# Two mixed recurrent-attention layers ending in a top-4 expert MLP

A Trainium2 kernel in raw Bass, and a series of changes to it. Each change is traced through the code, then its result is given.

The kernel is written with one hand-synchronised program per engine queue, and all order between queues comes from semaphores. After two mixing layers and a router, tokens are sorted into `n_blocks` expert blocks of 128 rows, and each queue runs a software-pipelined `Fori` loop over those blocks. Per block, the sync queue loads six weight slots, Pool gathers the rows and broadcasts the biases `bgu` and `bdn`, and the tensor engine fills `ps` banks 0 to 3 (gate and up), 4 and 5 (down) and 6 and 7 (transposes). The vector engine forms `h_row` in `swiglu` and `y_row` in `outputs`, while the scalar engine computes sigmoids, copies transposes out and stores `y_row` to `y_slots`. Counting semaphores such as `y_done` (two per block) and `y_stored` (16 per block) keep single-buffered tiles from being overwritten early, and at the end Pool gathers the stored rows into `y_pick` for the weighted sum.

## The inputs

The reference program's inputs, by name, type and shape:

~~~text
x: float32 [1, 512, 1024]
mix_norm_pre: float32 [1, 1024]
mix_norm_post: float32 [1, 1024]
mlp_norm_pre: float32 [1, 1024]
mlp_norm_post: float32 [1, 1024]
w_in: float32 [1, 1024, 2560]
conv_w: float32 [1, 4, 512]
conv_b: float32 [1, 512]
w_rgate: float32 [1, 8, 64, 64]
b_rgate: float32 [1, 512]
w_igate: float32 [1, 8, 64, 64]
b_igate: float32 [1, 512]
lru_lambda: float32 [1, 512]
w_out: float32 [1, 1024, 1024]
w_ff_in: float32 [1, 1024, 4096]
w_ff_out: float32 [1, 4096, 1024]
c_2: float32 [1, 1024]
ada_w_2: float32 [1, 1024, 6144]
ada_b_2: float32 [1, 6144]
mix_pre_g_2: float32 [1, 1024]
mix_post_g_2: float32 [1, 1024]
ffn_pre_g_2: float32 [1, 1024]
ffn_post_g_2: float32 [1, 1024]
w_in_2: float32 [1, 1024, 2064]
w_alpha_2: float32 [1, 16, 256]
b_alpha_2: float32 [1, 256]
gla_norm_g_2: float32 [1, 128]
s5_lambda_re_2: float32 [1, 32, 64]
s5_lambda_im_2: float32 [1, 32, 64]
s5_log_dt_2: float32 [1, 32]
s5_b_re_2: float32 [1, 32, 64, 16]
s5_b_im_2: float32 [1, 32, 64, 16]
s5_c_re_2: float32 [1, 32, 16, 64]
s5_c_im_2: float32 [1, 32, 16, 64]
s5_d_2: float32 [1, 32, 16]
s5_glu_w_2: float32 [1, 512, 512]
s5_glu_b_2: float32 [1, 512]
w_out_2: float32 [1, 1024, 1024]
router_w_2: float32 [1, 1024, 32]
router_b_2: float32 [1, 32]
exp_w_gu_2: float32 [1, 32, 1024, 2048]
exp_b_gu_2: float32 [1, 32, 2048]
exp_w_down_2: float32 [1, 32, 1024, 1024]
exp_b_down_2: float32 [1, 32, 1024]
~~~

## The kernel

This version passes the check below. Parts that the changes do not touch are left out, as marked.

~~~python
import math
from contextlib import ExitStack
import numpy as np
import concourse.bass as bass
from concourse import mybir
F32 = mybir.dt.float32
I32 = mybir.dt.int32
U32 = mybir.dt.uint32
ALU = mybir.AluOpType
ACT = mybir.ActivationFunctionType
AX = mybir.AxisListType
P = 128
T = 512
NT = T // P
D = 1024
KD = D // P
EPS = 1e-6
HALF = 512
FF = 4 * D
NF = FF // P
HEADS, DH = 8, 64
NEG = -1.0e30
LRU_C = 8.0
CONV = 4
NL = 4
GH, GDK, GDV, CH = 4, 64, 128, 64
NCH = T // CH
TAU = 16.0
SG, SC, SS = 32, 16, 64
NQ = SG // 2
SL = 8
SNC = T // SL
NPOW = SL + 1
TWO_PI = 2.0 * math.pi
PI_A = 6.28125
PI_B = 0.0019350051879882812
PI_C = TWO_PI - PI_A - PI_B
ROUND = 12582912.0
PI_MAX = 3.1415925
NE, TOPK = 32, 4
SWI_ALPHA, SWI_LIMIT = 1.702, 7.0
MAX_EXTRA = (T * TOPK - 1) // P
MAX_BLOCKS = NE + MAX_EXTRA
SLOTS = (MAX_BLOCKS + 1) * P
DRING = 4
RING = 6
BLK = KD * HALF
SCR = 22336
VECS = [("mix_norm_pre", 8), ("mlp_norm_pre", 8), ("mix_pre_g_2", 8), ("ffn_pre_g_2", 8),
# ... lines 50 to 52 left out
NVEC = sum(n for _, n in VECS)
COL = {}
for _i, (_name, _n) in enumerate(VECS):
    COL[_name] = (sum(n for _, n in VECS[:_i]), _n)
N_SMALL = 16
N_S5 = 2 + 1 + SL
ST_SS, ST_R, ST_PS, ST_DEN, ST_MX = 0, 4, 8, 16, 32
ST_LAM, ST_MOD, ST_PG, ST_GR, ST_DEC = 64, 96, 112, 128, 160
ST_N = 192
def bank_plan():
    turns, plan, count = [0] * 8, {}, [0]
    def give(key, bank=None):
        if bank is None:
            bank, count[0] = count[0] % 8, count[0] + 1
        plan[key] = (bank, turns[bank])
        turns[bank] += 1
    def norm(s):
        return [("norm", s, i, h) for i in range(NT) for h in range(2)]
# ... lines 71 to 97 left out
def weight_plan():
    return ([("w_in", c) for c in (3, 4, 0, 1, 2)] + [("ada", c) for c in range(12)]
            + [("w_out", c) for c in range(2)] + [("ff_in", c) for c in range(8)]
            + [("ff_out", c) for c in range(8)]
            + [("w_in_2", c) for c in (0, 3, 1, 2)] + [("s5", c) for c in range(3)]
            + [("s5_glu", 0)] + [("w_out_2", c) for c in range(2)])
def program(nc, a, out):
# ... lines 105 to 107 left out
    with ExitStack() as ctx:
        def sb(name, shape, dt=F32):
            return ctx.enter_context(nc.sbuf_tensor(name, shape, dt))
        def scratch(name, shape, dt=F32):
            return nc.dram_tensor(name, shape, dt, kind="Internal").ap()
        sems = {}
        def S(name):
            if name not in sems:
                sems[name] = ctx.enter_context(nc.semaphore(name))
            return sems[name]
# ... lines 118 to 146 left out
        def view(at, *shape, of=scr):
            ap = of[:, at:at + math.prod(shape)]
            if len(shape) == 1:
                return ap
            names = "abcd"[:len(shape)]
            return ap.rearrange(f"p ({' '.join(names)}) -> p {' '.join(names)}",
                                **dict(zip(names, shape)))
        def col(name, k=0, n=1):
            return cols[:, COL[name][0] + k:COL[name][0] + k + n]
        def over(ap, axis, n):
            ap = ap.unsqueeze(axis)
            shape = list(ap.shape)
            shape[axis] = n
            return ap.broadcast_to(shape)
        def slot(s):
            return ring[:, s * BLK:(s + 1) * BLK] if s < DRING else scr[:, (s - DRING) * BLK:(s - DRING + 1) * BLK]
# ... lines 163 to 224 left out
        ps = ctx.enter_context(nc.psum_tensor("ps", [P, 8, HALF], F32))
        bank_full = [S(f"bank_full{b}") for b in range(8)]
        bank_copied = [S(f"bank_copied{b}") for b in range(8)]
        def full(eng, key):
            b, turn_no = plan[key]
            eng.wait_ge(bank_full[b], turn_no + 1)
            return ps[:, b, :]
        def copied(eng, key):
            b, turn_no = plan[key]
            eng.wait_ge(bank_copied[b], turn_no + 1)
        def out_of(key, ins):
            ins.then_inc(bank_copied[plan[key][0]], 1)
        def lam(n):
            return st[:, ST_LAM + NL * n:ST_LAM + NL * (n + 1)]
        def stepper(eng, name):
            n = [0]
            def step(ins):
                n[0] += 1
                ins.then_inc(S(name), 1)
                eng.wait_ge(S(name), n[0])
            return step
        block = ctx.enter_context(nc.Block())
        @block.sync
        def _(sp):
            for i in range(NT):
                sp.dma_start(x_res[:, i, :], a["x"][0, i * P:(i + 1) * P, :]).then_inc(S("x_in"), 16)
            def source(name, c):
                if name == "ff_out":
                    return a["w_ff_out"][0, c * HALF:(c + 1) * HALF, :].rearrange("(k p) n -> p k n", p=P)
                w = {"ada": "ada_w_2", "ff_in": "w_ff_in", "s5_glu": "s5_glu_w_2"}.get(name, name)
                at = c * HALF + (16 if (name, c) == ("w_in_2", 3) else 0)
                return a[w][0, :, at:at + HALF].rearrange("(k p) n -> p k n", p=P)
# ... lines 257 to 261 left out
            def block_free(n):
                name, c = blocks[n]
                if name == "ada" and c < 11:
                    sp.wait_ge(S("ada_used"), c + 1)
                elif name == "ada":
                    full(sp, "ada")
                elif name == "ff_out" and c < 7:
                    sp.wait_ge(S("ff_out_used"), c + 1)
                elif name == "ff_out":
                    full(sp, ("f2", NT - 1, 1))
                else:
                    full(sp, last_job[name](c))
# ... lines 274 to 286 left out
            def expert_blocks(e, b):
                for j in range(RING):
                    if not isinstance(b, int):
                        if j < 4:
                            sp.wait_ge(S("gu_full"), 4 * b + j - 3)
                        else:
                            sp.wait_ge(S("dn_full"), 2 * b + j - 5)
                    w = a["exp_w_gu_2"] if j < 4 else a["exp_w_down_2"]
                    at = (j % 2) * D + (j // 2) * HALF if j < 4 else (j - 4) * HALF
                    src = w[0, bass.ds(e, 1), :, at:at + HALF].rearrange("o (k p) n -> p (o k) n", p=P)
                    sp.dma_start(slot(j).rearrange("p (k n) -> p k n", k=KD), src).then_inc(S(f"part_in{j}"), 16)
# ... lines 298 to 301 left out
            sp.wait_ge(S("blocks_known"), 1)
            n_blocks = NE + sp.value_load(blk_e[0:1, 63:64], min_val=0, max_val=MAX_EXTRA)
            with sp.Fori(1, n_blocks) as b:
                e = sp.value_load(blk_e[0:1, bass.ds(b, 1)], min_val=0, max_val=NE - 1)
                expert_blocks(e, b)
# ... lines 307 to 311 left out
        def _(pool):
# ... lines 313 to 315 left out
                                         base=0, pattern=[[-1, P]], channel_multiplier=1))
            step(nc.gpsimd.memset(ones[:], 1.0))
            step(nc.gpsimd.memset(before[:], 1.0))
            step(nc.gpsimd.affine_select(out=before[:], in_=before[:], compare_op=ALU.is_gt, fill=0.0,
                                         base=0, pattern=[[1, P]], channel_multiplier=-1))
            step(nc.gpsimd.memset(eps[:], EPS))
            step(nc.gpsimd.memset(mask_f, 1.0))
            step(nc.gpsimd.affine_select(out=mask_f, in_=mask_f, compare_op=ALU.is_ge, fill=0.0,
                                         base=0, pattern=[[0, NT], [1, P]], channel_multiplier=-1))
            step(nc.gpsimd.memset(mask_f[0:CH, :, CH:P], 0.0))
            step(nc.gpsimd.iota(dist, pattern=[[-P, NT], [-1, P]], base=(NT - 1) * P, channel_multiplier=1))
            step(nc.gpsimd.iota(step_i, pattern=[[1, SNC]], base=0, channel_multiplier=0))
            step(nc.gpsimd.iota(tok_id[:], pattern=[[P, NT]], base=0, channel_multiplier=1))
            step(nc.gpsimd.memset(zero, 0.0))
            step(nc.gpsimd.memset(chunk_go[:], 1.0))
            nc.gpsimd.memset(chunk_go[:, ::CH], 0.0).then_inc(S("constants"), 1)
            pool.wait_ge(S("constants"), 1)
            pool.dma_start(slot_token.rearrange("(b s) o -> b (s o)", s=P), zero[0:MAX_BLOCKS + 1, 0:P].bitcast(I32))\
                .then_inc(S("slots_cleared"), 16)
            pool.dma_start(y_slots[NE * P:, :].rearrange("(s b) (h d) -> s (b h) d", s=P, h=2),
                           over(zero, 1, 2 * (SLOTS // P - NE))).then_inc(S("slots_cleared"), 16)
            pool.wait_ge(S("slots_cleared"), 32)
            pool.wait_ge(S("slots_known"), 1)
            for n in range(NT * TOPK):
                pool.indirect_dma_start(slot_token[:, :], bass.IndirectOffsetOnAxis(posi[:, n:n + 1], 0),
                                        tok_id[:, n // TOPK:n // TOPK + 1], None).then_inc(S("slots_filled"), 16)
            pool.wait_ge(S("slots_filled"), 16 * NT * TOPK)
            pool.wait_ge(S("xs_stored"), 16 * NT)
            pool.wait_ge(S("blocks_known"), 1)
            def gather(b):
                pool.dma_start(slot_idx[:], slot_token[bass.ds(b * P, P), :]).then_inc(S("idx_in"), 16)
                pool.wait_ge(S("idx_in"), 16 * b + 16)
                if not isinstance(b, int):
                    pool.wait_ge(S("xgT_full"), b)
                pool.sem_inc(S("gather_clear"), 1)
                pool.indirect_dma_start(xg, None, xs_dram[:, :], bass.IndirectOffsetOnAxis(slot_idx[:, 0:1], 0))\
                    .then_inc(S("xg_in"), 16)
                pool.wait_ge(S("xg_in"), 16 * b + 16)
            def gate_bias(e, b):
                pool.dma_start(bgu_row[0:1, :], a["exp_b_gu_2"][0, bass.ds(e, 1), :]).then_inc(S("bgu_in"), 16)
                pool.wait_ge(S("bgu_in"), 16 * b + 16)
                if not isinstance(b, int):
                    pool.wait_ge(S("gu_copied"), 4 * b)
                pool.sem_inc(S("gate_bias_clear"), 1)
                nc.gpsimd.partition_broadcast(bgu, bgu_row[0:1, :], P).then_inc(S("bgu_ready"), 1)
                pool.wait_ge(S("bgu_ready"), b + 1)
            def down_bias(e, b):
                pool.dma_start(bdn_row[0:1, :], a["exp_b_down_2"][0, bass.ds(e, 1), :]).then_inc(S("bdn_in"), 16)
                pool.wait_ge(S("bdn_in"), 16 * b + 16)
                pool.wait_ge(S("y_done"), 2 * b)
                pool.sem_inc(S("down_bias_clear"), 1)
                nc.gpsimd.partition_broadcast(bdn, bdn_row[0:1, :], P).then_inc(S("bdn_ready"), 1)
                pool.wait_ge(S("bdn_ready"), b + 1)
            n_blocks = NE + pool.value_load(blk_e[0:1, 63:64], min_val=0, max_val=MAX_EXTRA)
            def expert(b):
                return pool.value_load(blk_e[0:1, bass.ds(b, 1)], min_val=0, max_val=NE - 1)
            gather(0)
            gate_bias(0, 0)
            with pool.Fori(1, n_blocks) as b:
                gather(b)
                gate_bias(expert(b), b)
                down_bias(expert(b - 1), b - 1)
            gather(n_blocks)
            down_bias(expert(n_blocks - 1), n_blocks - 1)
            pool.wait_ge(S("y_stored"), 16 * n_blocks)
            pool.sem_inc(S("pick_clear"), 1)
            for n in range(NT * TOPK):
                pool.indirect_dma_start(y_pick[n], None, y_slots[:, :],
                                        bass.IndirectOffsetOnAxis(posi[:, n:n + 1], 0)).then_inc(S(f"y_in{n // TOPK}"), 16)
            for i in range(NT):
                pool.wait_ge(S(f"y_in{i}"), 16 * TOPK)
        @block.scalar
        def _(act):
            step = stepper(act, "act_step")
            af = nc.scalar.activation
            small = [(cols[:], a["cols"]), (par, a["s5_par"]), (b_r, a["s5_b_re"]), (b_i, a["s5_b_im"]),
                     (c_r, a["s5_c_re"]), (c_i, a["s5_c_im"]), (s5_d[:], a["s5_d"]), (w_gate[:, 0], a["w_rgate"]),
                     (w_gate[:, 1], a["w_igate"]), (w_alpha[:], a["w_alpha_2"][0]),
                     (gla_g[:], a["gla_norm_g_2"][0].partition_broadcast(P)),
                     (router_w[:], a["router_w_2"][0].rearrange("(k p) n -> p k n", p=P)),
                     (router_b[:], a["router_b_2"][0].partition_broadcast(P)),
                     (post_g[:, 0, :], a["mix_norm_post"][0].partition_broadcast(P)),
                     (post_g[:, 1, :], a["mlp_norm_post"][0].partition_broadcast(P)),
                     (w_a16[:], a["w_in_2"][0, :, 1536:1552].rearrange("(k p) n -> p k n", p=P))]
            assert len(small) == N_SMALL
            for dst, src in small:
                act.dma_start(dst, src).then_inc(S("small_in"), 16)
            def squares(s, dst, sem_name, count):
                for i in range(NT):
                    act.wait_ge(S(sem_name), count(i))
                    if i:
                        act.wait_ge(S(f"norm{s}_sum"), i)
                    af(dst, x_res[:, i, :], ACT.Square, accum_out=st[:, ST_SS + i:ST_SS + i + 1])\
                        .then_inc(S(f"norm{s}_sum"), 1)
                act.wait_ge(S(f"norm{s}_sum"), NT)
                af(st[:, ST_R:ST_R + NT], st[:, ST_SS:ST_SS + NT], ACT.Sqrt, scale=1.0 / D, bias=eps[:, 0:1])\
                    .then_inc(S(f"norm{s}_root"), 1)
            act.wait_ge(S("constants"), 1)
            squares(1, junk, "x_in", lambda i: 16 * NT)
            act.wait_ge(S("small_in"), 16 * N_SMALL)
            af(silu_c[:], col("c_2", 0, KD), ACT.Silu).then_inc(S("silu_c"), 1)
            act.wait_ge(S("att_count"), 1)
            af(att_bias[:], cnt_t, ACT.Ln).then_inc(S("att_log"), 1)
            af(s5_s[:, 0, :], par[:, 0, :], ACT.Exp).then_inc(S("s5_dt"), 1)
            act.wait_ge(S("s5_pow"), 1)
            step(af(pw_l, pw_l, ACT.Exp))
            step(af(pw_i, pw_th, ACT.Sin))
            af(pw_r, pw_t, ACT.Sin).then_inc(S("s5_sin"), 1)
            act.wait_ge(S("s5_ang"), 1)
            af(turn[:, 1], ang_r, ACT.Sin).then_inc(S("s5_turn"), 1)
            act.wait_ge(S("s5_ang"), 2)
            af(turn[:, 0], ang_r, ACT.Sin).then_inc(S("s5_turn"), 1)
            act.wait_ge(S("s5_turn"), 3)
            act.dma_start(turn_dram, turn.rearrange("p a b c -> p (a b c)")).then_inc(S("turn_stored"), 16)
            for n in range(BLK // HALF):
# ... lines 431 to 498 left out
            def post_squares(s, key):
                for n in range(2):
                    for i in range(NT):
                        bank = full(act, key(i, n))
                        c = ST_PS + NT * n + i
                        if c > ST_PS:
                            act.wait_ge(S(f"post{s}_sum"), NT * n + i)
                        af(post_tmp[:, 0, :], bank, ACT.Square, accum_out=st[:, c:c + 1])\
                            .then_inc(S(f"post{s}_sum"), 1)
                act.wait_ge(S(f"post{s}_both"), 1)
                af(st[:, ST_R:ST_R + NT], st[:, ST_R:ST_R + NT], ACT.Sqrt, scale=1.0 / D, bias=eps[:, 0:1])\
                    .then_inc(S(f"post{s}_root"), 1)
# ... lines 511 to 545 left out
                    bank = full(act, ("go", i, par_))
                    for hh in range(2):
                        c = ST_GR + 4 * i + 2 * par_ + hh
                        step(af(a16[:, 0:GDV], bank[:, hh * GDV:(hh + 1) * GDV], ACT.Square,
                                accum_out=st[:, c:c + 1]))
                r = st[:, ST_GR + 4 * i:ST_GR + 4 * i + 4]
                af(r, r, ACT.Sqrt, scale=1.0 / GDV, bias=eps[:, 0:1]).then_inc(S("gla_root"), 1)
            for i in range(NT):
                out_of(("gt", i), af(actT[:, 0:4, i * P:(i + 1) * P],
                                     full(act, ("gt", i)).rearrange("p (m n) -> p m n", m=4), ACT.Copy))
            for par_ in range(2):
                for q8 in range(2):
                    bank = full(act, ("Y", par_, q8))
                    dst = s5_y.rearrange("p (q r) c -> p q r c", r=2)[:, q8 * 8:(q8 + 1) * 8, par_, :]
                    out_of(("Y", par_, q8), af(dst, bank.rearrange("p (q c) -> p q c", q=8), ACT.Copy))
            for par_ in range(2):
                for q8 in range(2):
                    copied(act, ("Y", par_, q8))
            yd = y_dram.rearrange("(g h) (j c) -> j h g c", h=SC, j=SL)
            for j in range(SL):
                act.dma_start(yd[j], s5_y[j * SC:(j + 1) * SC, :, :]).then_inc(S("y5_stored"), 16)
            act.wait_ge(S("y5_stored"), 16 * SL)
            act.dma_start(yT, y_dram.rearrange("(m p) n -> p m n", p=P)).then_inc(S("y5_in"), 16)
            act.wait_ge(S("y5_in"), 16)
            for m in range(4):
                af(yT[:, m, :], yT[:, m, :], ACT.Gelu_apprx_tanh).then_inc(S("y5_gelu"), 1)
            for m in range(4):
                bank = full(act, ("glu", m))
                if m >= 2:
                    act.wait_ge(S("s5_out"), m - 1)
                out_of(("glu", m), af(sig[:, m % 2, :], bank, ACT.Sigmoid, bias=col("s5_glu_b_2", m)))
            post_squares(3, lambda i, n: ("wo", 2, i, n))
            squares(4, junk4, "x_mix2", lambda i: i + 1)
            for i in range(NT):
                act.wait_ge(S("xn4_ready"), i + 1)
                act.dma_start(xs_dram[i * P:(i + 1) * P, :], xs[:, i, :]).then_inc(S("xs_stored"), 16)
            act.wait_ge(S("top_diff"), 1)
            af(gate[:], gate[:], ACT.Exp).then_inc(S("top_exp"), 1)
            act.wait_ge(S("blocks_known"), 1)
            n_blocks = NE + act.value_load(blk_e[0:1, 63:64], min_val=0, max_val=MAX_EXTRA)
            def input_out(b):
                act.wait_ge(S("xgT_full"), b + 1)
                for k in range(KD):
                    ins = af(xgT[:, k, :], ps[:, 6 + k // 4, (k % 4) * P:(k % 4 + 1) * P], ACT.Identity,
                             scale=st[:, ST_MOD + 8 + k:ST_MOD + 9 + k], bias=col("ada_b_2", 3 * KD + k))
                ins.then_inc(S("xgT_ready"), 1)
            def gates(b):
                for hf in range(2):
                    act.wait_ge(S("sw_gate"), 2 * b + hf + 1)
                    act.wait_ge(S("sw_done"), 2 * b + hf)
                    af(sw_s, sw_g, ACT.Sigmoid, scale=SWI_ALPHA).then_inc(S("sw_sig"), 1)
            def hidden_out(b):
                act.wait_ge(S("hT_full"), b + 1)
                for half in range(2):
                    ins = af(hT[:, 4 * half:4 * half + 4, :], ps[:, 6 + half, :].rearrange("p (k s) -> p k s", k=4),
                             ACT.Copy)
                ins.then_inc(S("hT_ready"), 1)
            def store(b):
                act.wait_ge(S("y_done"), 2 * b + 2)
                act.dma_start(y_slots[bass.ds(b * P, P), :], y_row).then_inc(S("y_stored"), 16)
            input_out(0)
            gates(0)
            input_out(1)
            hidden_out(0)
            with act.Fori(1, n_blocks) as b:
                gates(b)
                input_out(b + 1)
                store(b - 1)
                hidden_out(b)
            store(n_blocks - 1)
            for i in range(NT):
                act.wait_ge(S("ff_ready"), i + 1)
                r = st[:, ST_SS + i:ST_SS + i + 1]
                step(af(junk4, ff[:, i, :], ACT.Square, accum_out=r))
                af(r, r, ACT.Sqrt, scale=1.0 / D, bias=eps[:, 0:1]).then_inc(S("ff_root"), 1)
            act.wait_ge(S("ff_root"), NT)
        @block.vector
        def _(dve):
            step = stepper(dve, "dve_step")
            tt, ts, stt = nc.vector.tensor_tensor, nc.vector.tensor_scalar, nc.vector.scalar_tensor_tensor
            cp, scan = nc.vector.tensor_copy, nc.vector.tensor_tensor_scan
            dve.wait_ge(S("constants"), 1)
            step(cp(gla_mask[:], mask_f))
            step(cp(step_f, step_i))
            def norm(s, gain, shift=None):
                r = st[:, ST_R:ST_R + NT]
                dve.wait_ge(S(f"norm{s}_root"), 1)
                step(nc.vector.reciprocal(r, r))
                def rows(i):
                    if s < 4 and i >= 2:
                        full(dve, ("norm", s, i - 2, 1))
                    dst = xs[:, i, :] if s == 4 else xn[:, i % 2, :]
                    ts(dst, x_res[:, i, :], r[:, i:i + 1], None, ALU.mult).then_inc(S(f"xn{s}_ready"), 1)
                def transposed(i):
                    for h in range(2):
                        key = ("norm", s, i, h)
                        bank = full(dve, key).rearrange("p (k n) -> p k n", n=P)
                        dst = actT[:, 4 * h:4 * h + 4, i * P:(i + 1) * P]
                        out_of(key, tt(dst, bank, over(gain[:, 4 * h:4 * h + 4], 2, P), ALU.mult))
                        if shift is not None:
                            copied(dve, key)
                            tt(dst, dst, over(shift[:, 4 * h:4 * h + 4], 2, P), ALU.add)\
                                .then_inc(S(f"norm{s}_half"), 1)
                rows(0)
                for i in range(1, NT):
                    rows(i)
                    transposed(i - 1)
                transposed(NT - 1)
            dve.wait_ge(S("small_in"), 16 * N_SMALL)
            norm(1, col("mix_norm_pre", 0, KD))
# ... lines 656 to 667 left out
            def reduced(dst, src, k, quarter):
                step(ts(k, src, 1.0 / TWO_PI, 0.25 * quarter, ALU.mult, ALU.add))
                step(ts(k, k, ROUND, None, ALU.add))
                step(ts(k, k, -ROUND, None, ALU.add))
                step(stt(dst, k, -PI_A, src, ALU.mult, ALU.add))
                step(stt(dst, k, -PI_B, dst, ALU.mult, ALU.add))
                step(stt(dst, k, -PI_C, dst, ALU.mult, ALU.add))
                if quarter:
                    step(ts(dst, dst, 0.5 * math.pi, None, ALU.add))
                return ts(dst, dst, PI_MAX, -PI_MAX, ALU.min, ALU.max)
# ... lines 678 to 966 left out
            bank = full(dve, "rk")
            step(cp(rank.rearrange("p i e -> p (i e)"), bank[:, 0:NT * NE]))
            out_of("rk", cp(cnt_e, bank[:, NT * NE:(NT + 1) * NE]))
            copied(dve, "rk")
            step(ts(ov, cnt_e, float(P), None, ALU.is_gt))
            step(stt(ov, cnt_e, float(2 * P), ov, ALU.is_gt, ALU.add))
            step(stt(ov, cnt_e, float(3 * P), ov, ALU.is_gt, ALU.add))
            step(scan(ov_in, ones[:, 0:NE], ov, 0.0, ALU.mult, ALU.add))
            step(tt(base_hi, ov_in, ov, ALU.subtract))
            step(ts(base_hi, base_hi, float(NE - 1), float(P), ALU.add, ALU.mult))
            step(stt(base_d, e_f, float(P), base_hi, ALU.mult, ALU.subtract))
            step(ts(pos, rank, float(P), None, ALU.is_lt))
            step(tt(pos, pos, over(base_d, 1, NT), ALU.mult))
            step(tt(pos, pos, over(base_hi, 1, NT), ALU.add))
            step(tt(pos, pos, rank, ALU.add))
            for i in range(NT):
                step(tt(prod[:, i], pick[:, i], over(pos[:, i, :], 1, TOPK), ALU.mult))
            step(nc.vector.tensor_reduce(posf, prod.rearrange("p i k e -> p (i k) e"), AX.X, ALU.add))
            cp(posi[:], posf).then_inc(S("slots_known"), 1)
            step(tt(le_f[0:1], over(ov_in[0:1], 1, MAX_EXTRA + 1), over(step_f[0:1, 0:MAX_EXTRA + 1], 2, NE), ALU.is_le))
            step(nc.vector.tensor_reduce(blk_f[0:1, 0:MAX_EXTRA + 1], le_f[0:1], AX.X, ALU.add))
            step(ts(blk_f[0:1, 0:MAX_EXTRA + 1], blk_f[0:1, 0:MAX_EXTRA + 1], float(NE - 1), None, ALU.min))
            step(cp(blk_e[0:1, 0:NE], e_f[0:1]))
            step(cp(blk_e[0:1, NE:NE + MAX_EXTRA + 1], blk_f[0:1, 0:MAX_EXTRA + 1]))
            dve.wait_ge(S("top_exp"), 1)
            step(nc.vector.tensor_reduce(gsum, gate[:], AX.X, ALU.add))
            step(nc.vector.reciprocal(gsum, gsum))
            step(tt(gate[:], gate[:], over(gsum, 2, TOPK), ALU.mult))
            cp(blk_e[0:1, 63:64], ov_in[0:1, NE - 1:NE]).then_inc(S("blocks_known"), 1)
            dve.wait_ge(S("blocks_known"), 1)
            n_blocks = NE + dve.value_load(blk_e[0:1, 63:64], min_val=0, max_val=MAX_EXTRA)
            def swiglu(b):
                dve.wait_ge(S("bgu_ready"), b + 1)
                for hf in range(2):
                    half = slice(hf * HALF, (hf + 1) * HALF)
                    dve.wait_ge(S("gu_full"), 4 * b + 2 * hf + 1)
                    tt(sw_t, ps[:, 2 * hf, :], bgu[:, half], ALU.add).then_inc(S("gu_copied"), 1)
                    dve.wait_ge(S("gu_copied"), 4 * b + 2 * hf + 1)
                    ts(sw_g, sw_t, SWI_LIMIT, None, ALU.min).then_inc(S("sw_gate"), 1)
                    dve.wait_ge(S("gu_full"), 4 * b + 2 * hf + 2)
                    tt(sw_u, ps[:, 2 * hf + 1, :], bgu[:, D + hf * HALF:D + (hf + 1) * HALF], ALU.add)\
                        .then_inc(S("gu_copied"), 1)
                    dve.wait_ge(S("gu_copied"), 4 * b + 2 * hf + 2)
                    ts(sw_u, sw_u, SWI_LIMIT, -SWI_LIMIT, ALU.min, ALU.max).then_inc(S("sw_clip"), 1)
                    dve.wait_ge(S("sw_clip"), 2 * b + hf + 1)
                    dve.wait_ge(S("sw_gate"), 2 * b + hf + 1)
                    stt(sw_p, sw_u, 1.0, sw_g, ALU.add, ALU.mult).then_inc(S("sw_up"), 1)
                    dve.wait_ge(S("sw_up"), 2 * b + hf + 1)
                    dve.wait_ge(S("sw_sig"), 2 * b + hf + 1)
                    dve.wait_ge(S("hT_full"), b)
                    tt(h_row[:, half], sw_p, sw_s, ALU.mult).then_inc(S("sw_done"), 1)
            def outputs(b):
                dve.wait_ge(S("bdn_ready"), b + 1)
                dve.wait_ge(S("y_stored"), 16 * b)
                for n in range(2):
                    half = slice(n * HALF, (n + 1) * HALF)
                    dve.wait_ge(S("dn_full"), 2 * b + n + 1)
                    tt(y_row[:, half], ps[:, 4 + n, :], bdn[:, half], ALU.add).then_inc(S("y_done"), 1)
            swiglu(0)
            with dve.Fori(1, n_blocks) as b:
                swiglu(b)
                outputs(b - 1)
            outputs(n_blocks - 1)
            for i in range(NT):
                dve.wait_ge(S(f"y_in{i}"), 16 * TOPK)
                step(ts(ff[:, i, :], y_pick[TOPK * i], gate[:, i, 0:1], None, ALU.mult))
                for k in range(1, TOPK):
                    ins = stt(ff[:, i, :], y_pick[TOPK * i + k], gate[:, i, k:k + 1], ff[:, i, :], ALU.mult, ALU.add)
                    if k < TOPK - 1:
                        step(ins)
                ins.then_inc(S("ff_ready"), 1)
            for i in range(NT):
                r = st[:, ST_SS + i:ST_SS + i + 1]
                dve.wait_ge(S("ff_root"), i + 1)
                step(nc.vector.reciprocal(r, r))
                step(stt(ff[:, i, :], ff[:, i, :], r, post_g[:, 1, :], ALU.mult, ALU.mult))
                tt(x_res[:, i, :], x_res[:, i, :], ff[:, i, :], ALU.add).then_inc(S("x_final"), 1)
            dve.wait_ge(S("x_final"), NT)
        @block.tensor
        def _(pe):
            mm = nc.tensor.matmul
            def take(key):
                b, turn_no = plan[key]
                if turn_no:
                    pe.wait_ge(bank_copied[b], turn_no)
                return ps[:, b, :]
            def done(key, ins):
                ins.then_inc(bank_full[plan[key][0]], 1)
            def weights(key, k=KD):
                n = block_no[key]
                pe.wait_ge(S(f"block_in{n % DRING}"), 16 * (n // DRING + 1))
                w = slot(n % DRING)
                return w.rearrange("p (k n) -> p k n", k=k) if key[0] != "s5_glu" else \
                    w[:, 0:4 * HALF].rearrange("p (k n) -> p k n", k=4)
            def transposes(s):
                for i in range(NT):
                    pe.wait_ge(S(f"xn{s}_ready"), i + 1)
                    row = xs[:, i, :] if s == 4 else xn[:, i % 2, :]
                    for h in range(2):
                        key = ("norm", s, i, h)
                        bank = take(key)
                        for k in range(4):
                            ins = nc.tensor.transpose(bank[:, k * P:(k + 1) * P],
                                                      row[:, (4 * h + k) * P:(4 * h + k + 1) * P], ident[:])
                        done(key, ins)
            def normed(s):
                if s in (3, 4):
                    pe.wait_ge(S(f"norm{s}_half"), 2 * NT)
                else:
                    for i in range(NT):
                        for h in range(2):
                            copied(pe, ("norm", s, i, h))
            def by_channel(w, keys):
                for m, key in enumerate(keys):
                    bank = take(key)
                    for k in range(KD):
                        ins = mm(bank, w[:, k, m * P:(m + 1) * P], actT[:, k, :], start=(k == 0), stop=(k == KD - 1))
                    done(key, ins)
                return ins
            def by_token(w, keys):
                for i, key in enumerate(keys):
                    bank = take(key)
                    for k in range(KD):
                        ins = mm(bank, actT[:, k, i * P:(i + 1) * P], w[:, k, :], start=(k == 0), stop=(k == KD - 1))
                    done(key, ins)
                return ins
# ... lines 1093 to 1137 left out
            def scores(i, h):
                half, n = slice(DH * (h % 2), DH * (h % 2 + 1)), (i + 1) * P
                done(("s", i, h), mm(take(("s", i, h))[:, 0:n], qT[half, h // 2, i * P:(i + 1) * P], kT[half, h // 2, 0:n],
                                     start=True, stop=True))
# ... lines 1142 to 1292 left out
            pe.wait_ge(S("y5_gelu"), 4)
            for m in range(4):
                bank = take(("glu", m))
                for k in range(4):
                    ins = mm(bank, w[:, k, m * P:(m + 1) * P], yT[:, k, :], start=(k == 0), stop=(k == 3))
                done(("glu", m), ins)
            for i in range(NT):
                copied(pe, ("gt", i))
            pe.wait_ge(S("s5_out"), 4)
            for c in range(2):
                by_token(weights(("w_out_2", c)), [("wo", 2, i, c) for i in range(NT)])
            transposes(4)
            normed(4)
            bank = take("lg")
            for i in range(NT):
                for k in range(KD):
                    ins = mm(bank[:, i * NE:(i + 1) * NE], actT[:, k, i * P:(i + 1) * P], router_w[:, k, :],
                             start=(k == 0), stop=(k == KD - 1))
            done("lg", ins)
            pe.wait_ge(S("mask_ready"), NT)
            bank = take("rk")
            for i in range(NT + 1):
                for j in range(min(i + 1, NT)):
                    ins = mm(bank[:, i * NE:(i + 1) * NE], before[:] if j == i else ones[:], mask[:, j, :],
                             start=(j == 0), stop=(j == min(i, NT - 1)))
            done("rk", ins)
            copied(pe, "rk")
            pe.wait_ge(S("blocks_known"), 1)
            n_blocks = NE + pe.value_load(blk_e[0:1, 63:64], min_val=0, max_val=MAX_EXTRA)
            def input_in(b):
                pe.wait_ge(S("xg_in"), 16 * b + 16)
                if not (isinstance(b, int) and b < 2):
                    pe.wait_ge(S("hT_ready"), b - 1)
                for k in range(KD):
                    ins = nc.tensor.transpose(ps[:, 6 + k // 4, (k % 4) * P:(k % 4 + 1) * P], xg[:, k * P:(k + 1) * P],
                                              ident[:])
                ins.then_inc(S("xgT_full"), 1)
            def gate_up(b):
                pe.wait_ge(S("xgT_ready"), b + 1)
                for j in range(4):
                    pe.wait_ge(S(f"part_in{j}"), 16 * b + 16)
                    if not isinstance(b, int):
                        pe.wait_ge(S("gu_copied"), 4 * b + j - 3)
                    w = slot(j).rearrange("p (k n) -> p k n", k=KD)
                    for k in range(KD):
                        ins = mm(ps[:, j, :], xgT[:, k, :], w[:, k, :], start=(k == 0), stop=(k == KD - 1))
                    ins.then_inc(S("gu_full"), 1)
            def down(b):
                pe.wait_ge(S("hT_ready"), b + 1)
                pe.wait_ge(S("y_done"), 2 * b)
                for n in range(2):
                    pe.wait_ge(S(f"part_in{4 + n}"), 16 * b + 16)
                    w = slot(4 + n).rearrange("p (k n) -> p k n", k=KD)
                    for k in range(KD):
                        ins = mm(ps[:, 4 + n, :], hT[:, k, :], w[:, k, :], start=(k == 0), stop=(k == KD - 1))
                    ins.then_inc(S("dn_full"), 1)
            def hidden_in(b):
                pe.wait_ge(S("sw_done"), 2 * b + 2)
                pe.wait_ge(S("xgT_ready"), b + 2)
                for k in range(KD):
                    ins = nc.tensor.transpose(ps[:, 6 + k // 4, (k % 4) * P:(k % 4 + 1) * P], h_row[:, k * P:(k + 1) * P],
                                              ident[:])
                ins.then_inc(S("hT_full"), 1)
            input_in(0)
            gate_up(0)
            input_in(1)
            hidden_in(0)
            with pe.Fori(1, n_blocks) as b:
                gate_up(b)
                input_in(b + 1)
                down(b - 1)
                hidden_in(b)
            down(n_blocks - 1)
_LARGE = ["x", "mix_norm_post", "mlp_norm_post", "w_in", "w_out", "w_ff_in", "w_ff_out", "ada_w_2", "w_in_2",
          "w_alpha_2", "gla_norm_g_2", "s5_glu_w_2", "w_out_2", "router_w_2", "router_b_2", "exp_w_gu_2",
          "exp_b_gu_2", "exp_w_down_2", "exp_b_down_2"]
def laid_out(inputs):
    arrays = {name: np.ascontiguousarray(inputs[name]) for name in _LARGE}
    arrays["cols"] = np.ascontiguousarray(
        np.concatenate([np.asarray(inputs[name]).reshape(n, P) for name, n in VECS]).T)
    def states(x):
        x = np.asarray(x).reshape(NQ, 2 * SS, -1)
        return np.ascontiguousarray(x.transpose(1, 0, 2))
    step = np.broadcast_to(np.asarray(inputs["s5_log_dt_2"]).reshape(SG, 1), (SG, SS))
    arrays["s5_par"] = np.ascontiguousarray(np.concatenate(
        [states(x) for x in (step, inputs["s5_lambda_re_2"], inputs["s5_lambda_im_2"])], axis=2).transpose(0, 2, 1))
    for name in ("s5_b_re", "s5_b_im"):
        arrays[name] = states(inputs[name + "_2"])
    for name in ("s5_c_re", "s5_c_im"):
        arrays[name] = states(np.asarray(inputs[name + "_2"])[0].transpose(0, 2, 1))
    arrays["s5_d"] = np.ascontiguousarray(np.asarray(inputs["s5_d_2"]).reshape(NQ, 2, SC).transpose(2, 1, 0))
    for name in ("w_rgate", "w_igate"):
        w = np.asarray(inputs[name])[0]
        n = w.shape[1]
        two = np.zeros((P, NL, P), w.dtype)
        for g in range(2):
            two[g * n:(g + 1) * n, :, g * n:(g + 1) * n] = w[g::2].transpose(1, 0, 2)
        arrays[name] = two
    return arrays
def kernel(**inputs):
    import concourse.bacc as bacc
    from concourse.bass_utils import run_bass_kernel_spmd
    nc = bacc.Bacc("TRN2", target_bir_lowering=False, num_devices=1)
    arrays = {f"in_{name}": x for name, x in laid_out(inputs).items()}
    handles = {name[3:]: nc.dram_tensor(name, x.shape, mybir.dt.from_np(x.dtype), kind="ExternalInput").ap()
               for name, x in arrays.items()}
    out = nc.dram_tensor("out", (1, T, D), F32, kind="ExternalOutput").ap()
    program(nc, handles, out)
    result = run_bass_kernel_spmd(nc, [arrays], core_ids=[0])
    return result.results[0]["out"]
~~~

## The check

Each version is built for the chip and then run in the instruction-level simulator with its race detector on. The run must end, and the outputs must be finite and agree with the reference within bounds. A version can fail by a data race (a PSUM bank conflict among them), a semaphore race, a deadlock, NaN or inf, wrong values, a read of memory that it has not written, or a refusal by the build. The simulator fills memory that was never written with NaN and refuses most reads of bytes that still belong to an earlier tile.

## Change 1, to the kernel above

~~~diff
--- before.py
+++ after.py
@@ -362,7 +362,7 @@
             def down_bias(e, b):
                 pool.dma_start(bdn_row[0:1, :], a["exp_b_down_2"][0, bass.ds(e, 1), :]).then_inc(S("bdn_in"), 16)
                 pool.wait_ge(S("bdn_in"), 16 * b + 16)
-                pool.wait_ge(S("y_done"), 2 * b)
+                pool.wait_ge(S("y_done"), 2 * b + 1)
                 pool.sem_inc(S("down_bias_clear"), 1)
                 nc.gpsimd.partition_broadcast(bdn, bdn_row[0:1, :], P).then_inc(S("bdn_ready"), 1)
                 pool.wait_ge(S("bdn_ready"), b + 1)
@@ -1022,6 +1022,7 @@
                     half = slice(n * HALF, (n + 1) * HALF)
                     dve.wait_ge(S("dn_full"), 2 * b + n + 1)
                     tt(y_row[:, half], ps[:, 4 + n, :], bdn[:, half], ALU.add).then_inc(S("y_done"), 1)
+            dve.sem_inc(S("y_done"), 1)
             swiglu(0)
             with dve.Fori(1, n_blocks) as b:
                 swiglu(b)
~~~

The change adds one increment of `y_done` by the vector engine before `swiglu(0)` and raises the `y_done` wait in `down_bias` by one. Two things are to be checked: whether the wait for `2 * b + 2` in `store` still covers both halves of `y_row`, and whether `down` still writes `ps` banks 4 and 5 only after `outputs` has read the previous block from them.

`store(b)` waits by `act.wait_ge(S("y_done"), 2 * b + 2)` and then sends all 1024 columns of `y_row`. `outputs` raises `y_done` once per 512-column half. With the count starting at 1, the first addition of `outputs(0)` brings it to 2, which is all that `store(0)` asks for. The second addition still stands behind its wait for `dn_full` 2, and the only wait of `outputs(0)` on `y_stored` is for 0. The DMA therefore reads `y_row[:, 512:1024]` with no line ordering it against the addition that writes those columns. Block 0 can be stored with a half that is not yet written.

`down(b)` waits for `2 * b`, which now stands for 2b - 1 additions and leaves out the read of bank 5. For `down(n_blocks - 1)` the `hT_ready` wait adds nothing, because `store(n_blocks - 2)` ahead of `hidden_out` is short by the same one. That second fault belongs to the last block, so the race on `y_row` in block 0 is met first.

Verdict: it fails with a data race.

Result: the version failed with a data race.

~~~text
RaceCondition: Single-core race (core 0)
WRITE(scr) without proper synchronization with prior op READ(scr) that updates y_stored to 16, but this WRITE only waited on y_stored >= 0. The prior op is SDMA packets on HWDGE queue of Activation (qActDynamicHW) engines 0,1,2,3,4,5,6,7,8,9,10,11,12,13,14,15 (#62 on engine 0).
Prior Instruction I-1302 : ACT DMACopy out=[dt.float32@y_slots_set:R[Activation_tmp_1300][[1024, 128], [1, 1024]], R64[Activation_bcreg1_lo:Activation_bcreg1_hi]] in=[dt.float32@scr_set+14336:[[22336, 128], [1, 1024]], R64[Activation_bcreg1_lo:Activation_bcreg1_hi]] queue=qActDynamicHW mode=Copy oob_is_err=True cce_op=AluOpType.bypass single_packet=False ant_dge_precooked=True  update:S[y_stored]+=16
[cut]
~~~

## Change 2, to the kernel above

~~~diff
--- before.py
+++ after.py
@@ -362,7 +362,7 @@
             def down_bias(e, b):
                 pool.dma_start(bdn_row[0:1, :], a["exp_b_down_2"][0, bass.ds(e, 1), :]).then_inc(S("bdn_in"), 16)
                 pool.wait_ge(S("bdn_in"), 16 * b + 16)
-                pool.wait_ge(S("y_done"), 2 * b)
+                pool.wait_ge(S("y_done"), 2 * b + 1)
                 pool.sem_inc(S("down_bias_clear"), 1)
                 nc.gpsimd.partition_broadcast(bdn, bdn_row[0:1, :], P).then_inc(S("bdn_ready"), 1)
                 pool.wait_ge(S("bdn_ready"), b + 1)
@@ -377,7 +377,7 @@
                 down_bias(expert(b - 1), b - 1)
             gather(n_blocks)
             down_bias(expert(n_blocks - 1), n_blocks - 1)
-            pool.wait_ge(S("y_stored"), 16 * n_blocks)
+            pool.wait_ge(S("y_stored"), 16 * n_blocks + 16)
             pool.sem_inc(S("pick_clear"), 1)
             for n in range(NT * TOPK):
                 pool.indirect_dma_start(y_pick[n], None, y_slots[:, :],
@@ -592,7 +592,8 @@
             def gates(b):
                 for hf in range(2):
                     act.wait_ge(S("sw_gate"), 2 * b + hf + 1)
-                    act.wait_ge(S("sw_done"), 2 * b + hf)
+                    if not isinstance(b, int) or hf:
+                        act.wait_ge(S("sw_done"), 2 * b + hf)
                     af(sw_s, sw_g, ACT.Sigmoid, scale=SWI_ALPHA).then_inc(S("sw_sig"), 1)
             def hidden_out(b):
                 act.wait_ge(S("hT_full"), b + 1)
@@ -601,8 +602,9 @@
                              ACT.Copy)
                 ins.then_inc(S("hT_ready"), 1)
             def store(b):
-                act.wait_ge(S("y_done"), 2 * b + 2)
+                act.wait_ge(S("y_done"), 2 * b + 3)
                 act.dma_start(y_slots[bass.ds(b * P, P), :], y_row).then_inc(S("y_stored"), 16)
+            act.sem_inc(S("y_stored"), 16)
             input_out(0)
             gates(0)
             input_out(1)
@@ -1013,15 +1015,17 @@
                     stt(sw_p, sw_u, 1.0, sw_g, ALU.add, ALU.mult).then_inc(S("sw_up"), 1)
                     dve.wait_ge(S("sw_up"), 2 * b + hf + 1)
                     dve.wait_ge(S("sw_sig"), 2 * b + hf + 1)
-                    dve.wait_ge(S("hT_full"), b)
+                    if not isinstance(b, int):
+                        dve.wait_ge(S("hT_full"), b)
                     tt(h_row[:, half], sw_p, sw_s, ALU.mult).then_inc(S("sw_done"), 1)
             def outputs(b):
                 dve.wait_ge(S("bdn_ready"), b + 1)
-                dve.wait_ge(S("y_stored"), 16 * b)
+                dve.wait_ge(S("y_stored"), 16 * b + 16)
                 for n in range(2):
                     half = slice(n * HALF, (n + 1) * HALF)
                     dve.wait_ge(S("dn_full"), 2 * b + n + 1)
                     tt(y_row[:, half], ps[:, 4 + n, :], bdn[:, half], ALU.add).then_inc(S("y_done"), 1)
+            dve.sem_inc(S("y_done"), 1)
             swiglu(0)
             with dve.Fori(1, n_blocks) as b:
                 swiglu(b)
@@ -1339,7 +1343,7 @@
                     ins.then_inc(S("gu_full"), 1)
             def down(b):
                 pe.wait_ge(S("hT_ready"), b + 1)
-                pe.wait_ge(S("y_done"), 2 * b)
+                pe.wait_ge(S("y_done"), 2 * b + 1)
                 for n in range(2):
                     pe.wait_ge(S(f"part_in{4 + n}"), 16 * b + 16)
                     w = slot(4 + n).rearrange("p (k n) -> p k n", k=KD)
~~~

The change starts `y_done` at 1 and `y_stored` at 16 by engine increments, raises waits on both by those amounts, and skips waits for zero in `gates(0)` and `swiglu(0)`. Two things are to be checked: whether every wait on `y_done` and `y_stored` stands for the same event as before, and whether `y_stored` may take an engine's increment before its first DMA.

`dve.sem_inc(S("y_done"), 1)` runs once, ahead of `swiglu(0)`, so after a additions `y_done` is a + 1. `down_bias` and `down` wait for 2b + 1, which is 2b additions, and `store` for 2b + 3, which is 2b + 2. After s stores `y_stored` is 16s + 16: `outputs` waits for b stores and Pool for all n_blocks. At b = 0 the waits for 1 and 16 are met by the two engine increments, which depend on no block. The skipped waits asked `sw_done` and `hT_full` for 0 and held nothing back.

`act.sem_inc(S("y_stored"), 16)` precedes every `store` on the same queue. The Trainium skill's "DMA: Bandwidth & Descriptors" asks for 0 at a semaphore's first DMA use, a rule the check does not list. That page also has each engine add 1 after its data, 16 per DMA. `outputs(b)` waits for store b - 1 before `store(b)` can go, so one store is in flight, and each multiple of 16 above the starting 16 marks a landed store.

Verdict: it passes the check.

Result: the version passed the check.

## Change 3, on top of change 2

~~~diff
--- before.py
+++ after.py
@@ -1343,7 +1343,7 @@
                     ins.then_inc(S("gu_full"), 1)
             def down(b):
                 pe.wait_ge(S("hT_ready"), b + 1)
-                pe.wait_ge(S("y_done"), 2 * b + 1)
+                pe.wait_ge(S("y_done"), 2 * b)
                 for n in range(2):
                     pe.wait_ge(S(f"part_in{4 + n}"), 16 * b + 16)
                     w = slot(4 + n).rearrange("p (k n) -> p k n", k=KD)
~~~

The change lowers the tensor engine's wait on `y_done` in `down` from `2 * b + 1` to `2 * b`, while `y_done` still starts at 1. Two things are to be checked: whether the matmuls into `ps` bank 5 start only after `outputs(b - 1)` has read it, and whether the `hT_ready` wait implies, through `store` and `hidden_out`, that both those additions are done.

`outputs(b - 1)` reads bank 4 in its first addition and bank 5 in its second, which is addition 2b overall. With `y_done` starting at 1, the value `2 * b` is reached after 2b - 1 additions. This wait therefore covers bank 4 and leaves bank 5 to the line above it, `pe.wait_ge(S("hT_ready"), b + 1)`.

Increment b + 1 of `hT_ready` comes from `hidden_out(b)`. For b of 1 or more, that call follows `store(b - 1)` in the scalar loop, and the store waits for 2(b - 1) + 3 = 2b + 1, reached only when 2b additions have completed. The Trainium skill's PSUM page gives the scalar queue as strict FIFO, so the copies of `hidden_out(b)` start behind that wait. `down(n_blocks - 1)` is covered in the same way by `store(n_blocks - 2)` in the last trip. For b = 0 no `outputs` call precedes, and `hT_ready` 1 still puts `down(0)` behind `swiglu(0)`. Bank 5 is written only after its read.

Verdict: it passes the check.

Result: the version passed the check.
